# A change to a kernel

A Trainium2 kernel in Tile. Each change is traced through the code before it is run; then its result is given, and at the end why.

## The inputs

From the reference program:

~~~python
D_MODEL = 1024
BATCH = 1
SEQ = 1024
DEPTH = 1
GRID_W = 64
CTX_LEN = 256
N_MOD = 6
MLSTM_HEADS = 4
MLSTM_DQK = 128
MLSTM_DV = 256
MLSTM_CHUNK = 64
CONV_K = 5
DIFF_HEADS = 8
DIFF_HEAD_DIM = 64
Q_BLOCK = 128
ROPE_BASE = 10000.0
ROPE_AXIS_DIM = DIFF_HEAD_DIM // 2
ROPE_FREQS = ROPE_AXIS_DIM // 2
FFN_HIDDEN = -(-8 * D_MODEL // (3 * 256)) * 256
M_QK_W = MLSTM_HEADS * MLSTM_DQK
M_V_W = MLSTM_HEADS * MLSTM_DV
M_GATES = 4 * MLSTM_HEADS
DA_W = DIFF_HEADS * 2 * DIFF_HEAD_DIM
IN_SIZES = (M_QK_W, M_QK_W, M_V_W, M_V_W, M_GATES, DA_W, DA_W, DA_W, D_MODEL, D_MODEL)
IN_WIDTH = sum(IN_SIZES)
IN_SPLIT_POINTS = tuple(int(s) for s in np.cumsum(IN_SIZES)[:-1])
kernel_name = 'hybrid_mlstm_diffattn_dit_block'
_drawn_inputs = setup_inputs
def setup_inputs(seed: int = 0) -> dict:
    key = jax.random.key(seed)
    ks = jax.random.split(key, 32)
    def nrm(k, shape, s):
        return jax.random.normal(k, shape, jnp.float32) * s
    fg_base = jnp.linspace(3.0, 6.0, MLSTM_HEADS, dtype=jnp.float32)[None, :]
    b_gate = jnp.concatenate([
        nrm(ks[9], (DEPTH, MLSTM_HEADS), 0.1),
        fg_base + nrm(ks[10], (DEPTH, MLSTM_HEADS), 0.1),
        nrm(ks[11], (DEPTH, MLSTM_HEADS), 0.1),
        fg_base + nrm(ks[12], (DEPTH, MLSTM_HEADS), 0.1)], axis=-1)
    return {
        'x': nrm(ks[0], (BATCH, SEQ, D_MODEL), 1.0),
        'c': nrm(ks[1], (BATCH, D_MODEL), 1.0),
        'ctx': nrm(ks[2], (BATCH, CTX_LEN, D_MODEL), 1.0),
        'c_ctx': nrm(ks[3], (D_MODEL,), 1.0),
        'w_mod': nrm(ks[4], (DEPTH, D_MODEL, N_MOD * D_MODEL), D_MODEL ** -0.5),
        'b_mod': nrm(ks[5], (DEPTH, N_MOD * D_MODEL), 0.02),
        'norm1': 1.0 + nrm(ks[6], (DEPTH, D_MODEL), 0.02),
        'norm2': 1.0 + nrm(ks[7], (DEPTH, D_MODEL), 0.02),
        'w_in': nrm(ks[8], (DEPTH, D_MODEL, IN_WIDTH), D_MODEL ** -0.5),
        'b_gate': b_gate,
        'conv_w': nrm(ks[13], (DEPTH, CONV_K, 2 * M_QK_W), CONV_K ** -0.5),
        'conv_b': nrm(ks[14], (DEPTH, 2 * M_QK_W), 0.02),
        'mlstm_norm': 1.0 + nrm(ks[15], (DEPTH, M_V_W), 0.02),
        'q_norm': 1.0 + nrm(ks[16], (DEPTH, DIFF_HEAD_DIM), 0.02),
        'k_norm': 1.0 + nrm(ks[17], (DEPTH, DIFF_HEAD_DIM), 0.02),
        'lam_vecs': nrm(ks[18], (DEPTH, 4, DIFF_HEAD_DIM), 0.1),
        'diff_norm': 1.0 + nrm(ks[19], (DEPTH, 2 * DIFF_HEAD_DIM), 0.02),
        'w_branch_a': nrm(ks[20], (DEPTH, M_V_W, D_MODEL), M_V_W ** -0.5),
        'w_branch_b': nrm(ks[21], (DEPTH, DA_W, D_MODEL), DA_W ** -0.5),
        'w_out': nrm(ks[22], (DEPTH, D_MODEL, D_MODEL), D_MODEL ** -0.5),
        'w_ffn_in': nrm(ks[23], (DEPTH, D_MODEL, 2 * FFN_HIDDEN), D_MODEL ** -0.5),
        'w_ffn_out': nrm(ks[24], (DEPTH, FFN_HIDDEN, D_MODEL), FFN_HIDDEN ** -0.5),
    }
def setup_inputs(seed=0):
    import zlib
    import numpy as np
    out = dict(_drawn_inputs(seed))
    spreads = {}
    factors = {'norm1': 8.0,
     'norm2': 11.518,
     'conv_b': 200.0,
     'mlstm_norm': 94.022,
     'q_norm': 8.0,
     'k_norm': 8.0,
     'diff_norm': 80.003}
    for name, (base, spread) in spreads.items():
        noise = np.random.default_rng([zlib.crc32(name.encode()), seed]).standard_normal(out[name].shape)
        drawn = base * np.exp(spread * noise) if base else spread * noise
        out[name] = jnp.asarray(drawn.astype(out[name].dtype))
    for name, factor in factors.items():
        out[name] = (out[name] * factor).astype(out[name].dtype)
    return out
~~~

## The kernel

This version passes the check below. Parts that the changes do not touch are left out, as marked.

~~~python
import heapq
import math
from contextlib import ExitStack
import numpy as np
import concourse.bass as bass
import concourse.tile as tile
from concourse import mybir
F32 = mybir.dt.float32
F32R = mybir.dt.float32r
AF = mybir.ActivationFunctionType
ALU = mybir.AluOpType
AX = mybir.AxisListType
PSUM = bass.MemoryType.PSUM
DRAM = bass.MemoryType.DRAM
P = 128
D = 1024
S = 1024
CT = 256
KK = D // P
NT = S // P
NCT = CT // P
TOK = S + CT
NCH = TOK // P
MH = 4
# ... lines 25 to 29 left out
KEYS = TOK
# ... lines 31 to 45 left out
LB = 1
# ... lines 47 to 56 left out
KO = 1
KB = 1
# ... lines 59 to 66 left out
class Engine:
    def __init__(self, rec, name):
        self._rec, self._name = rec, name
    def __getattr__(self, func):
        return lambda *args, **kw: self._rec.add(self._name, func, args, kw)
class Recorder:
# ... lines 73 to 80 left out
    def clear(self):
        self.ops, self.preds, self.hist = [], [], {}
        self.in_order = 0
    @staticmethod
    def runs(off, dims):
        dims = [(s, c) for s, c in dims if c > 1 and s != 0]
        lo = off + sum(min(0, s * (c - 1)) for s, c in dims)
        hi = off + sum(max(0, s * (c - 1)) for s, c in dims) + 1
        n = 1
        while dims and dims[-1][0] == n:
            n *= dims.pop()[1]
        starts = [off]
        for s, c in dims:
            if s < 0 or len(starts) * c > 32:
                return lo, hi, ((lo, hi),)
            starts = [x + s * k for x in starts for k in range(c)]
        return lo, hi, tuple((x, x + n) for x in starts)
    @staticmethod
    def region(ap):
        dims = ap.ap
        if ap.space == DRAM:
            lo = ap.offset + sum(min(0, s * (n - 1)) for s, n in dims)
            hi = ap.offset + sum(max(0, s * (n - 1)) for s, n in dims) + 1
            return 0, 1, lo, hi, ((lo, hi),)
# ... lines 105 to 114 stand in the diff
        if "out" in kw:
            outs.append(kw["out"])
        else:
            outs.append(aps.pop(0))
        if "accum_out" in kw:
# ... lines 120 to 126 stand in the diff
                h = self.hist.setdefault(ap.name, [])
                keep = []
                shared = ap.space == PSUM
                for e in h:
                    if e[0] < p1 and p0 < e[1] and e[2] < f1 and f0 < e[3] and (
                            (len(runs) == 1 and len(e[6]) == 1)
                            or any(a < d and c < b for a, b in runs for c, d in e[6])):
                        other = shared and (e[5] == i or self.ops[e[5]][0] != eng)
                        if (wr or e[4] or other) and e[5] != i:
                            preds.add(e[5])
                        if wr and p0 <= e[0] and e[1] <= p1 and f0 <= e[2] and e[3] <= f1 and (
                                len(runs) == 1 or runs == e[6]):
                            continue
                    keep.append(e)
                keep.append((p0, p1, f0, f1, wr, i, runs))
# ... lines 142 to 147 stand in the diff
        for s, c in outs[0].ap[1:]:
            n *= c
        n_in = 1
        for s, c in ins[0].ap[1:] if ins else ():
            n_in *= c
        if eng == "tensor":
            if func == "transpose":
                return 0.109
            if ins[0].dtype == F32R and ins[0].shape[0] < P:
                return n / 4800 + 0.003
            if ins[0].dtype == F32R:
                return n / 2400 * (1 if n >= 256 else 4) + 0.003
            if outs[0].shape[0] < P:
                return n / 1200
            return max(n / 600 + 0.005, 0.22)
        if eng == "vector":
# ... lines 164 to 167 left out
            fast = len(wide) <= 1 and all(a.space != PSUM for a in ins + outs) and func != "reduce_max" and func != "reduce_sum"
            return 0.07 + (0.00052 if fast else 0.00104) * n + 0.06 * sum(a.size() == P for a in ins[1:])
        if eng == "scalar":
            return (0.05 if ins[0].space == PSUM else 0.094) + 0.00083 * n + (0.09 if "accum_out" in kw else 0.0) + 0.1 * sum(a.size() == P for a in ins[1:])
        if eng == "gpsimd":
            if func == "dma_start":
                return 1.08
            if func == "tensor_tensor":
                return (0.147 + (0.00211 if n < 1024 else 0.00167) * n) if kw["op"] != ALU.pow else 0.3 + 0.165 * n
            return 0.163 + 0.00083 * n + 0.08 * sum(a.size() == P for a in ins[1:])
        return outs[0].nbytes() / 360e3
    def order(self):
        ops, preds = self.ops, self.preds
        n = len(ops)
        succ = [[] for _ in range(n)]
        left = [len(p) for p in preds]
        for i, p in enumerate(preds):
# ... lines 185 to 190 left out
        taken = set()
# ... lines 192 to 197 left out
        while len(out) < n:
            best = None
            for e in free:
# ... lines 201 to 220 left out
                if best is None or t < best[0]:
                    best = (t, e, i, bool(av))
            t, e, i, from_av = best
            if turn and e == "sync":
                taken.add(turn.pop())
# ... lines 226 to 245 left out
        return [i for _, i in out]
    def flush(self):
        for i in self.order():
            eng, func, args, kw = self.ops[i][:4]
            getattr(getattr(self.nc, eng), func)(*args, **kw)
        self.clear()
class Slots:
    def __init__(self, pool, bufs, psum):
        self.pool, self.bufs, self.psum = pool, bufs, psum
        self.tags = {}
    def tile(self, shape, dtype, name, tag=None, bufs=None, size=0):
        tag = tag or name
        n = 1
        for d in shape[1:]:
            n *= d
        if tag not in self.tags:
            size = -(-n // 512) * 512 if self.psum else -(-max(n, size) // LINE) * LINE
            self.tags[tag] = [[self.pool.tile([P, size], dtype, name=f"{name}{i}", tag=f"{tag}_{i}", bufs=1)
                               for i in range(bufs or self.bufs)], 0, shape[0], n]
        t = self.tags[tag]
        buf = t[0][t[1] % len(t[0])]
        t[1] += 1
        v = buf[0:shape[0], 0:n]
        if len(shape) == 2:
            return v
        names = "abcd"[:len(shape) - 1]
        return v.rearrange("p (" + " ".join(names) + ") -> p " + " ".join(names),
                           **{x: d for x, d in zip(names[1:], shape[2:])})
class Net:
    def __init__(self, tc, a):
        self.tc, self.nc, self.a = tc, Recorder(tc.nc), a
        self.split_on = "gpsimd"
    def pool(self, st, name, bufs=1, space=None, side=None):
        kw = dict(name=name, bufs=1, side=side)
        if space != DRAM:
            kw["reuse_waits"] = "tile"
        if space is not None:
            kw["space"] = space
        p = st.enter_context(self.tc.tile_pool(**kw))
# ... lines 285 to 288 left out
    def split_w(self, pools, key, src, width, group=""):
# ... lines 290 to 298 left out
        hi = wp.tile([P, width], F32R, name="wh", tag=f"wh{group}{width}")
        lo = wp.tile([P, width], F32R, name="wl", tag=f"wl{group}{width}")
        if self.split_on == "scalar":
            nc.scalar.copy(hi, r)
        else:
            nc.gpsimd.tensor_scalar(out=hi, in0=r, scalar1=1.0, scalar2=1.0, op0=ALU.mult, op1=ALU.mult)
        nc.vector.tensor_tensor(out=lo, in0=r, in1=hi.bitcast(F32), op=ALU.subtract)
        return hi, lo
    def line_up(self, st):
        st.enter_context(self.tc.tile_pool(name="pad", bufs=1, side="right")).tile([P, LINE // 2], F32, name="pad")
    def constants(self, st):
        nc, a = self.nc, self.a
        c = self.cst = self.pool(st, "cst")
        self.ident = c.tile([P, P], F32, name="ident")
        nc.sync.dma_start(self.ident, a["k_ident"])
        self.sel = c.tile([P, 2], F32, name="sel")
        nc.sync.dma_start(self.sel, a["k_sel"])
        self.one = c.tile([P, 1], F32, name="one")
# ... lines 317 to 328 left out
    def mod_tile(self, wp, ps, t, bufs=4):
        nc = self.nc
        R = ps.tile([P, 512], F32, name="modR", tag="modR")
        for i in range(4):
            w = wp.tile([P, 2, 512], F32, name="wm", tag="wm", bufs=bufs)
            nc.sync.dma_start(w, self.a["w_mod"][t][:, 2 * i:2 * i + 2, :])
            for k in range(2):
                kk = 2 * i + k
                g = kk % 4
                nc.tensor.matmul(R[32 * g:32 * g + 32, :], self.cpad[:, kk, :], w[:, k, :],
                                 start=(kk < 4), stop=(kk >= 4), skip_group_check=True)
        rs = wp.tile([P, 512], F32, name="modRs", tag="modRs")
        nc.scalar.copy(rs, R)
# ... lines 342 to 349 left out
    def rstd_of(self, pool, ssq, n, count, scale=1.0):
# ... lines 351 to 356 left out
    def phase_norm1(self, wpools):
        nc, a = self.nc, self.a
        with ExitStack() as st:
# ... lines 360 to 364 left out
            self.X = ps.tile([P, 512], F32, name="X", bufs=1)
# ... lines 366 to 369 left out
            def unit(x, t0=0):
                ssq = p.tile([P, 1], F32, name="ssq", tag="ssq")
                nc.scalar.activation(self.XL[:, KK - 2:KK, t0 * P:t0 * P + 512], x.rearrange("p (a b) -> p a b", a=2),
                                     AF.Square, accum_out=ssq)
# ... lines 374 to 376 left out
            def turned(xs, kk):
                pt = ps.tile([P, len(xs) * P], F32, name="pt", tag="pt")
                for t, x in enumerate(xs):
                    nc.tensor.transpose(pt[:, t * P:(t + 1) * P], x[:, kk * P:(kk + 1) * P], self.ident)
# ... lines 381 to 390 left out
            for kk in range(KK):
                nc.scalar.copy(ct[:, kk, :], turned(cr, kk))
            def modulate(half):
                hs = slice(4 * half, 4 * half + 4)
# ... lines 395 to 398 left out
                for kk in range(4 * half, 4 * half + 4):
                    t, hi = ct[:, kk, :], self.CH[:, kk, :]
                    nc.scalar.activation(hi, t, AF.Identity, scale=self.gn[:, kk, 1:2], bias=self.mod[:, kk, 1:2])
                    nc.vector.tensor_scalar(out=t, in0=t, scalar1=self.gn[:, kk, 1:2],
                                            scalar2=self.mod[:, kk, 1:2], op0=ALU.mult, op1=ALU.add)
                    nc.gpsimd.tensor_tensor(out=self.CL[:, kk, :], in0=t, in1=hi.bitcast(F32), op=ALU.subtract)
            for i, m in enumerate((0, 2, 1, 3)):
# ... lines 406 to 418 left out
            for t0 in (0, 4):
# ... lines 420 to 422 left out
                for kk in range(KK):
                    pt = turned(xs, kk)
                    hi = self.XH[:, kk, sl]
# ... lines 426 to 430 left out
            for h in range(AH):
# ... lines 432 to 434 left out
                hd = dict(w=dw[h], B=p.tile([P, 2, CT], F32R, name="Bc", tag="Bc"),
                          V=p.tile([P, NCT, 2 * P], F32R, name="Vc", tag="Vc"))
                fin = [self.attn_proj(ps, p, hd, t, ctx=True) for t in range(NCT)]
# ... lines 438 to 456 left out
    def gates(self, wpools, ps, rows_out, p, qk, wk):
        nc, a, tc = self.nc, self.a, self.tc
        AT, ET = self.AT, self.ET
        wh, wl = self.w_first[0]
# ... lines 461 to 477 left out
        nc.scalar.activation(t1, t1, AF.Exp, scale=-1.0)
        nc.scalar.activation(t1, t1, AF.Ln, bias=1.0)
# ... lines 480 to 519 left out
        nc.scalar.activation(pr[:, 1, :], pr[:, 1, :], AF.Exp)
        t1v = t1.rearrange("p (c s) -> p c s", c=NCH)
        nc.vector.tensor_tensor(out=t1v, in0=av, in1=ML.unsqueeze(2).to_broadcast([R, NCH, P]), op=ALU.subtract)
        nc.scalar.activation(W1[R:P, :], t1, AF.Exp)
        em = bf
        nc.vector.tensor_tensor(out=em, in0=bf, in1=Mf, op=ALU.add)
        nc.scalar.activation(em, em, AF.Exp, scale=-1.0)
# ... lines 527 to 531 left out
        for c in range(NCH):
            pt = ps.tile([P, P], F32, name="gpt", tag="tr")
            nc.tensor.transpose(pt, W1[:, c * P:(c + 1) * P], self.ident)
            nc.vector.tensor_copy(AT[:, c, :, :], pt.rearrange("p (g r) -> p g r", g=4)[:, :, 0:4])
            pt2 = ps.tile([P, R], F32, name="gpt2", tag="tr")
            nc.tensor.transpose(pt2, em[:, c * P:(c + 1) * P], self.ident[0:R, 0:R])
            nc.vector.tensor_copy(ET[:, c, :, :], pt2.rearrange("p (g r) -> p g r", g=2)[:, :, 0:4])
    def qk_conv(self, wpools, ps, work, h, which, out):
        nc, a = self.nc, self.a
        ci = which * MH + h
        wh, wl = self.split_w(wpools, "qk", a["w_qk"][h, which], 1024, "o" if ci == MH and KO else "")
        whv, wlv = wh.rearrange("p (k m) -> p k m", k=KK), wl.rearrange("p (k m) -> p k m", k=KK)
        wpair = [(whv[:, kk, :], wlv[:, kk, :]) for kk in range(KK)]
        for T, ctx, dest in out:
            pre = work.tile([P, T + 4], F32, name="pre", tag="pre")
            nc.vector.memset(pre[:, 0:2], 0.0)
            nc.vector.memset(pre[:, T + 2:T + 4], 0.0)
            for t0 in range(0, T, 512):
                n = min(512, T)
                pj = ps.tile([P, n], F32, name="pj", tag="pj")
                self.mm3(pj, wpair, self.xpairs(t0, n, ctx))
                nc.scalar.copy(pre[:, 2 + t0:2 + t0 + n], pj)
            acc = dest
            cw = self.convw
            nc.vector.tensor_scalar(out=acc, in0=pre[:, 0:T], scalar1=cw[:, ci, 0:1], scalar2=cw[:, ci, 5:6],
                                    op0=ALU.mult, op1=ALU.add)
            for k in range(1, CONV):
                nc.vector.scalar_tensor_tensor(out=acc, in0=pre[:, k:k + T], scalar=cw[:, ci, k:k + 1], in1=acc,
                                               op0=ALU.mult, op1=ALU.add)
            nc.scalar.activation(pre[:, 0:T], dest, AF.Tanh)
            nc.vector.scalar_tensor_tensor(out=dest, in0=pre[:, 0:T], scalar=1.0, in1=dest, op0=ALU.add, op1=ALU.mult)
    def phase_mlstm(self, wpools, hA_d):
        nc, a = self.nc, self.a
        with ExitStack() as st:
            c = self.pool(st, "mc", side="right")
            self.AT = c.tile([P, NCH, 4, 4], F32, name="AT")
            self.ET = c.tile([P, NCH, 2, 4], F32, name="ET")
            self.PR = c.tile([P, 8, 2 * NCH], F32, name="PR")
# ... lines 570 to 575 left out
            rows = {"M": dr.tile([8, TOK], F32, name="Md"), "pr": dr.tile([8, 2 * NCH], F32, name="prd")}
# ... lines 577 to 591 left out
            for h in range(MH):
                v = self.mlstm_values(wpools, ps, j, slots, h) if h == 0 else None
                qT = qk.tile([P, S], F32, name="qT", tag="qT")
                kT = qk.tile([P, TOK], F32, name="kT", tag="kT")
                self.qk_conv(wpools, ps, wk, h, 1, [(CT, True, kT[:, 0:CT]), (S, False, kT[:, CT:TOK])])
                self.qk_conv(wpools, ps, wk, h, 0, [(S, False, qT)])
# ... lines 598 to 603 left out
            for _ in range(NG1):
                next(self.gates_left)
            nc.rank = 0.0
    def proj256(self, wpools, src, group=""):
        out = []
        for half in range(2):
            wh, wl = self.split_w(wpools, "v", src[half], 1024, group)
            whv, wlv = wh.rearrange("p (k m) -> p k m", k=4), wl.rearrange("p (k m) -> p k m", k=4)
            out += [(whv[:, kk, :], wlv[:, kk, :]) for kk in range(4)]
        return out
    def mlstm_values(self, wpools, ps, j, slots, h):
        nc, a = self.nc, self.a
        wv = self.proj256(wpools, a["w_v"][h]) if h else self.w_first[1]
        v = [None] * NCH
        order = [0, 1, 2, 9, 3, 8, 4, 7, 5, 6]
        for n in order:
# ... lines 620 to 623 left out
            vh, vl = v[n] = slots.pop(0)
            eng, r = nc.vector, pj
            if h == 0:
                eng, r = nc.gpsimd, j.tile([P, DV], F32, name="vr", tag="so", bufs=OB)
                nc.scalar.copy(r, pj)
            nc.scalar.copy(vh[:, 0:DV], pj)
            eng.tensor_tensor(out=vl[:, 0:DV], in0=r, in1=vh[:, 0:DV].bitcast(F32), op=ALU.subtract)
        slots += [v[n] for n in (0, 1, 5, 6, 4, 7, 3, 8, 2, 9)]
        return v
    def mlstm_head(self, wpools, ps, wk, v, j, h, qT, kT, rows, maskd, hA_d):
# ... lines 634 to 640 left out
        seq = [[0, 1] + list(range(2, NCH)), [1, 0] + list(range(NCH - 1, 1, -1))]
        C = [None, None]
        done = set()
        for s in range(NCH):
            for d in range(2):
                n = seq[d][s]
                r = d * 4 + h
                tok = slice(n * P, (n + 1) * P)
                if n >= NCT:
                    t = n - NCT
                    jt = slice(t * P, (t + 1) * P)
# ... lines 652 to 654 left out
                    nc.vector.scalar_tensor_tensor(out=z, in0=Mb, scalar=self.AT[:, n, d, h:h + 1], in1=maskd[:, d, :],
                                                   op0=ALU.subtract, op1=ALU.max)
                    nc.scalar.activation(z, z, AF.Exp, scale=-1.0)
                    nc.scalar.activation(Mb, Mb, AF.Exp, scale=-1.0, bias=self.PR[:, r, n:n + 1])
                    nc.vector.scalar_tensor_tensor(out=Mb, in0=Mb, scalar=sc, in1=qT[:, jt], op0=ALU.mult, op1=ALU.mult)
                    qi = self.parts(j, Mb, f"qi{d}")
                    if n not in done:
                        pS = ps.tile([P, P], F32, name="pS", tag="S", bufs=1)
                        nc.tensor.matmul(pS, kT[:, tok], qT[:, jt], start=True, stop=True)
                        nc.scalar.activation(sq[:, t, :], pS, AF.Copy, scale=sc)
# ... lines 665 to 672 left out
                    if n not in done:
                        done.add(n)
                        nc.scalar.activation(hs[:, t, :], pn[:, 0:DV], AF.Copy, scale=den)
# ... lines 676 to 679 left out
                if s < NCH - 1:
                    pk = ps.tile([P, P], F32, name="pk", tag="tr")
                    nc.tensor.transpose(pk, kT[:, tok], self.ident)
                    kw = [j.tile([P, P], F32R, name="kw", tag=f"kw{x}{d}", bufs=KB) for x in "hl"]
                    wk_n = self.AT[:, n, 2 + d, h:h + 1]
                    nc.scalar.activation(kw[0], pk, AF.Copy, scale=wk_n)
                    nc.vector.scalar_tensor_tensor(out=kw[1], in0=pk, scalar=wk_n, in1=kw[0].bitcast(F32),
                                                   op0=ALU.mult, op1=ALU.subtract)
                    pC = ps.tile([P, DV + 2], F32, name="pC", tag="pC", bufs=1)
                    self.mm3(pC, [kw], [v[n]])
                    if C[d] is None:
                        Cn = j.tile([P, DV + 2], F32, name="Cn", tag=f"C{d}", bufs=1)
                        nc.vector.tensor_copy(Cn, pC)
                    else:
                        Cn = C[d][0]
                        nc.vector.scalar_tensor_tensor(out=Cn, in0=Cn, scalar=self.PR[:, r, NCH + n:NCH + n + 1],
                                                       in1=pC, op0=ALU.mult, op1=ALU.add)
                    C[d] = Cn, None
                    if seq[d][s + 1] >= NCT:
                        Cp = [j.tile([P, DV + 2], F32R, name="Cp", tag=f"C{x}{d}", bufs=1) for x in "hl"]
                        nc.scalar.copy(Cp[0], Cn)
                        nc.gpsimd.tensor_tensor(out=Cp[1], in0=Cn, in1=Cp[0].bitcast(F32), op=ALU.subtract)
                        C[d] = Cn, Cp
    def parts(self, j, x, tag):
        nc = self.nc
        hi = j.tile([P, P], F32R, name="hi", tag=tag + "h", bufs=HB2)
        lo = j.tile([P, P], F32R, name="lo", tag=tag + "l", bufs=LB)
        nc.scalar.copy(hi, x)
        nc.gpsimd.tensor_tensor(out=lo, in0=x, in1=hi.bitcast(F32), op=ALU.subtract)
        return hi, lo
    def mlstm_out(self, ps, wk, j, h, t, wo, hs, mn, hA_d):
# ... lines 711 to 714 left out
        nc.scalar.activation(so, po, AF.Tanh, scale=0.5)
# ... lines 716 to 719 left out
        nc.scalar.activation(jk, hs[:, t, :], AF.Square, accum_out=ssq)
# ... lines 721 to 723 left out
        for m in range(2):
            nc.tensor.transpose(pt[:, m, :], so[:, m * P:(m + 1) * P], self.ident)
        stg = j.tile([P, 2, P], F32, name="stg", tag="stg")
        nc.scalar.copy(stg, pt)
        nc.sync.dma_start(hA_d[2 * h:2 * h + 2, :, t * P:(t + 1) * P].rearrange("m p s -> p m s"), stg)
    def attn_constants(self, st):
# ... lines 730 to 732 left out
        self.ac = dict(dn=dn, nlam=nlam)
    def attn_tables(self, qk, t):
# ... lines 735 to 749 left out
        lv = t.tile([P, 4, HD], F32, name="lv", tag="pre", size=S + 4)
# ... lines 751 to 755 left out
        nc.vector.reduce_sum(l2, pr, axis=AX.X)
        nc.scalar.activation(l2, l2, AF.Exp)
        nc.vector.tensor_tensor(out=nlam, in0=l2[:, 1:2], in1=l2[:, 0:1], op=ALU.subtract)
        nc.vector.tensor_scalar(out=nlam, in0=nlam, scalar1=-LAM_INIT, scalar2=None, op0=ALU.add)
    def phase_attn(self, hA_d, hB_d):
        nc, a = self.nc, self.a
        with ExitStack() as st:
# ... lines 763 to 768 left out
            raw = self.pool(wst, "araw", side="right", bufs=2)
            wp = self.pool(wst, "aw", side="right", bufs=4)
            fp = self.pool(wst, "af", side="right", bufs=1)
            self.ps = ps
            self.X = ps.tile([P, 512], F32, name="X")
            self.gate_pools = fp, fp, fp, ps, "pp"
            fill = {"gate": self.gates_left, "mod": self.mod_fill(lambda: (fp, ps, "pp"))}
            def filler(kind, rank):
                nc.rank = rank
                next(fill[kind], None)
            nc.rank = -3.0
            heads = {0: self.attn_head(kv, 0)}
            self.split_on = "scalar"
            heads[0]["w"] = self.attn_weights((raw, wp), 0)
            self.split_on = "gpsimd"
# ... lines 784 to 792 stand in the diff
            lag()
            nc.rank = -1.5
            nextw = self.attn_weights((raw, wp), 1)
            for i in range(NG2):
                filler("gate", -1.0)
            G = AH * NT
            nc.rank = -2.0
            q = self.attn_query(j, heads[0], 0)
            cur = self.attn_scores(j, heads[0], q)
            q = self.attn_query(j, heads[0], 1)
            tail = lag = None
            for g in range(G):
                h, qt = divmod(g, NT)
                if qt == 0 and h + 1 < AH:
                    nc.rank = g + 0.4
                    heads[h + 1] = self.attn_head(kv, h + 1)
                    heads[h + 1]["w"] = nextw
                    todo = list(range(NT))
                nex = None
                if g + 1 < G:
                    hd = heads[(g + 1) // NT]
                    nc.rank = g + RK[0]
                    nex = self.attn_scores(j, hd, q)
                if g + 2 < G:
                    nc.rank = g + RK[2]
                    q = self.attn_query(j, heads[(g + 2) // NT], (g + 2) % NT)
                nc.rank = g + RK[3]
                fin = self.attn_values(j, heads[h], h, qt, cur, hB_d)
# ... lines 821 to 823 left out
                tail = fin
                if h + 1 < AH:
                    for _ in range(PROJ[qt]):
                        nc.rank = g + RK[5]
                        fin = self.attn_proj(ps, j, heads[h + 1], todo.pop(0))
                        if lag:
                            lag()
                        lag = fin
# ... lines 832 to 834 left out
                    for _ in range(MODS[qt]):
# ... lines 836 to 840 left out
                    for _ in range(GATE[qt]):
                        filler("gate", g + RK[6])
                else:
                    for _ in range(BR[qt]):
                        filler("branch", g + BRK)
                cur = nex
                if g == G - NT - 1:
                    for f in fill.values():
                        for _ in f:
# ... lines 850 to 856 left out
                    self.merge_pools(wst, ps, "pp", 3, 3)
# ... lines 858 to 865 left out
    def mod_fill(self, pools):
        nc, a = self.nc, self.a
        todo = []
        def column():
            u, acc = todo.pop(0)
# ... lines 871 to 874 left out
        for u in range(16, 48):
# ... lines 876 to 880 left out
            nc.vector.reduce_sum(acc, w.rearrange("p k m -> p m k"), axis=AX.X)
# ... lines 882 to 886 left out
        fp, ps, tag = pools()
        nc.vector.scalar_tensor_tensor(out=self.gn[:, :, 2], in0=self.mod[:, 32:40, 0], scalar=1.0,
                                       in1=self.cols[:, 56:64], op0=ALU.add, op1=ALU.mult)
        for gi, u0 in ((0, 16), (1, 40)):
            pt = ps.tile([KK, P], F32, name="mpt", tag=tag)
            nc.tensor.transpose(pt, self.mod[:, u0:u0 + KK, 0], self.ident)
            gr = fp.tile([KK, P], F32, name="mgr", tag="macc")
            nc.scalar.copy(gr, pt)
            nc.sync.dma_start(self.g_d[gi].rearrange("(k m) -> k m", k=KK), gr)
        yield
    def gate_fill(self):
        nc, a = self.nc, self.a
        for which, src in enumerate((a["w_ga"], a["w_gb"])):
            for m in range(KK):
                w = self.kpairs(self.split_w(self.gate_pools[:2], "ga", src[m], 1024))
                for half in range(2):
# ... lines 903 to 906 left out
                    nc.scalar.activation(tg, pg, AF.Tanh, scale=0.5)
# ... lines 908 to 913 left out
    def attn_head(self, kv, h):
        hd = dict(
            B=kv.tile([P, 2, KEYS], F32R, name="B", tag="B"),
            V=kv.tile([P, NCH, 2 * P], F32R, name="V", tag="V"),
            RQ=kv.tile([P, NT, P], F32, name="RQ", tag="RQ", bufs=1),
            rq=kv.tile([P, NT, 2], F32, name="rq", tag="rq", bufs=1))
        self.nc.gpsimd.dma_start(hd["B"][:, :, S:KEYS], self.Bc_d[h])
        self.nc.gpsimd.dma_start(hd["V"][:, NT:NCH, :], self.Vc_d[h])
        return hd
# ... lines 923 to 927 left out
    def attn_proj(self, ps, j, hd, t, ctx=False, pp=None):
# ... lines 929 to 931 left out
        if pp is None:
            pp = ps.tile([P, 384], F32, name="pp", tag="pp")
        self.mm3(pp[:, o:384], self.xpairs(t * P, P, ctx), hd["w"])
        V = hd["V"]
        nc.scalar.copy(V[:, t, 0:P], pp[:, 256:384])
        nc.vector.tensor_tensor(out=V[:, t, P:2 * P], in0=pp[:, 256:384], in1=V[:, t, 0:P].bitcast(F32), op=ALU.subtract)
        g0 = o // HD
        qk = j.tile([P, 4, HD], F32, name="qk", tag="qk")
        nc.scalar.copy(qk[:, g0:4, :], pp[:, o:256].rearrange("p (g f) -> p g f", f=HD))
# ... lines 941 to 943 left out
        nc.vector.reduce_sum(ssq[:, g0:4], sq[:, g0:4, :], axis=AX.X)
# ... lines 945 to 947 left out
        two = lambda x: x.unsqueeze(2).to_broadcast([P, 2, 2, HD])
        grp = lambda x: x.rearrange("p (w s) f -> p w s f", w=2)
        if not ctx:
            C2, S2 = self.ac["C2"], self.ac["S2"]
            nc.gpsimd.tensor_scalar(out=hd["rq"][:, t, :], in0=rs[:, 0:2], scalar1=HD ** -0.5, scalar2=1.0,
                                    op0=ALU.mult, op1=ALU.mult)
            qs = j.tile([P, 4, HD], F32, name="qs", tag="qs", bufs=1)
            nc.scalar.copy(qs.rearrange("p g (a b f) -> p (g a) b f", a=2, b=2)[:, :, ::-1, :],
# ... lines 956 to 958 left out
            nc.gpsimd.tensor_tensor(out=hd["RQ"][:, t, :].rearrange("p (g f) -> p g f", g=2), in0=qk[:, 0:2, :],
                                    in1=qs[:, 0:2, :], op=ALU.add)
            nc.gpsimd.tensor_tensor(out=qk[:, 2:4, :], in0=qk[:, 2:4, :], in1=qs[:, 2:4, :], op=ALU.add)
        else:
            nc.gpsimd.tensor_tensor(out=qk[:, 2:4, :], in0=qk[:, 2:4, :],
                                    in1=self.ac["kg"].unsqueeze(1).to_broadcast([P, 2, HD]), op=ALU.mult)
        def finish():
            kd = j.tile([P, 2, 2, HD], F32, name="kd", tag="kd", bufs=1)
            for s in range(2):
                nc.scalar.activation(kd[:, s, :, :], qk[:, 2 + s, :].unsqueeze(1).to_broadcast([P, 2, HD]), AF.Copy,
                                     scale=rs[:, 2 + s:3 + s])
            pk = self.X[:, 256:512].rearrange("p (s m) -> p s m", s=2)
            for s in range(2):
                nc.tensor.transpose(pk[:, s, :], kd[:, s, :, :].rearrange("p a f -> p (a f)"), self.ident)
            B = hd["B"][:, :, t * P:(t + 1) * P]
            nc.scalar.copy(B, pk)
# ... lines 975 to 997 stand in the diff
        for s in range(2):
            nc.gpsimd.tensor_scalar(out=qd[:, s], in0=hd["RQ"][:, qt, s * HD:(s + 1) * HD].unsqueeze(1)
                                    .to_broadcast([P, 2, HD]), scalar1=hd["rq"][:, qt, s:s + 1], scalar2=1.0,
                                    op0=ALU.mult, op1=ALU.mult)
        pq = self.X[:, 256:512].rearrange("p (s m) -> p s m", s=2)
        for s in range(2):
            nc.tensor.transpose(pq[:, s, :], qd[:, s, :, :].rearrange("p a f -> p (a f)"), self.ident)
        Ah = j.tile([P, 2, P], F32R, name="Ah", tag="Ah")
        Al = j.tile([P, 2, P], F32R, name="Al", tag="Al")
# ... lines 1007 to 1022 stand in the diff
        w = cur["e"]
        nc.vector.scalar_tensor_tensor(out=w, in0=e2, scalar=cf, in1=w, op0=ALU.mult, op1=ALU.add)
        return cur
    def attn_values(self, j, hd, h, qt, cur, hB_d):
# ... lines 1027 to 1039 stand in the diff
                                 stop=(half == 1 and k == NCH - 1))
        o = j.tile([P, P], F32, name="o", tag="o")
        nc.scalar.copy(o, po[:, P:2 * P])
        nc.vector.tensor_tensor(out=o, in0=po[:, 0:P], in1=o, op=ALU.add)
        jk = j.tile([P, 4, HD], F32, name="sq", tag="sq", bufs=1).rearrange("p g f -> p (g f)")[:, 0:P]
        ssq = j.tile([P, 1], F32, name="ossq", tag="ossq")
        nc.scalar.activation(jk, o, AF.Square, accum_out=ssq)
        z1 = cur["z"]
        ez = j.tile([P, 1], F32, name="ez", tag="ez")
        nc.vector.tensor_scalar(out=ez, in0=z1, scalar1=z1, scalar2=EPS, op0=ALU.mult, op1=ALU.mult)
        r = j.tile([P, 1], F32, name="orr", tag="orr")
        nc.vector.scalar_tensor_tensor(out=r, in0=ssq, scalar=1.0 / P, in1=ez, op0=ALU.mult, op1=ALU.add)
        nc.gpsimd.tensor_tensor(out=r, in0=r, in1=self.phalf[:, 0:1], op=ALU.pow)
        nc.gpsimd.tensor_scalar(out=o, in0=o, scalar1=r, scalar2=1.0, op0=ALU.mult, op1=ALU.mult)
        def finish():
            pt = self.X[:, 0:P]
            nc.tensor.transpose(pt, o, self.ident)
            stg = j.tile([P, P], F32, name="ostg", tag="ostg")
            nc.scalar.activation(stg, pt, AF.Copy, scale=self.ac["dn"])
# ... lines 1059 to 1063 left out
    def load_h(self, pool, src, kk, eng):
        nc = self.nc
        r = self.mp[0].tile([P, S], F32, name="hraw", tag="wr1024")
        nc.sync.dma_start(r, src[kk])
        hi = pool.tile([P, S], F32R, name="hh", tag=f"hh{kk}")
        lo = pool.tile([P, S], F32R, name="hl", tag=f"hl{kk}")
        nc.scalar.copy(hi, r)
        eng.tensor_tensor(out=lo, in0=r, in1=hi.bitcast(F32), op=ALU.subtract)
        return hi, lo
# ... lines 1073 to 1095 left out
    def phase_merge(self, st, hB_d):
# ... lines 1097 to 1099 left out
        with ExitStack() as st2:
# ... lines 1101 to 1103 left out
            for _ in self.fill["branch"]:
# ... lines 1105 to 1115 left out
            for m in range(KK):
                w = self.kpairs(self.split_w((raw, wp), "m", a["w_b"][m], 1024) if m >= 2 else wb[m])
                for half in range(2):
# ... lines 1119 to 1127 left out
                    hi = yh[:, half, m // 4, m % 4, :]
                    nc.scalar.activation(hi, ya, AF.Copy, scale=0.5)
                    nc.vector.scalar_tensor_tensor(out=yl[:, half, m // 4, m % 4, :], in0=ya, scalar=0.5,
                                                   in1=hi.bitcast(F32), op0=ALU.mult, op1=ALU.subtract)
# ... lines 1132 to 1138 left out
    def phase_out(self, yh, yl, w0, fw):
        nc, a = self.nc, self.a
        with ExitStack() as st:
# ... lines 1142 to 1154 left out
            def half_tile(t, half):
                hs = slice(half * 512, half * 512 + 512)
# ... lines 1157 to 1161 left out
            for i in range(NT + lead):
# ... lines 1163 to 1173 left out
                nc.scalar.activation(jk, x1[t], AF.Square, accum_out=ssq)
# ... lines 1175 to 1179 left out
                for k4 in range(0, KK, 4):
                    pt = ps.tile([P, 4, P], F32, name="pt2", tag="pt2")
                    xt = j.tile([P, 4, P], F32, name="xt2", tag="xt2")
                    for k in range(4):
                        nc.tensor.transpose(pt[:, k, :], jk[:, (k4 + k) * P:(k4 + k + 1) * P], self.ident)
# ... lines 1185 to 1187 left out
                    hi, lo = (y[:, t // 4, k4 // 4, :, (t % 4) * P:(t % 4 + 1) * P] for y in (yh, yl))
                    nc.scalar.copy(hi, xt)
                    nc.vector.tensor_tensor(out=lo, in0=xt, in1=hi.bitcast(F32), op=ALU.subtract)
    def half_pair(self, fw):
        return [fw.tile([P, 4, P], F32R, name=f"fw{x}", tag=f"fw{x}") for x in "hl"]
    def split_half(self, fw, src, neg=False):
# ... lines 1194 to 1196 left out
        if neg:
            nc.scalar.activation(h, r, AF.Copy, scale=-1.0)
            nc.vector.scalar_tensor_tensor(out=l, in0=r, scalar=-1.0, in1=h.bitcast(F32), op0=ALU.mult, op1=ALU.subtract)
        else:
            nc.scalar.copy(h, r)
            nc.vector.tensor_tensor(out=l, in0=r, in1=h.bitcast(F32), op=ALU.subtract)
# ... lines 1203 to 1210 left out
    def ffn_plain(self, hid, t, xh, xl, ps, bufs, sa, uo):
# ... lines 1212 to 1216 left out
        pb = ps.tile([P, 512], F32, name="pb", tag="B", bufs=bufs)
# ... lines 1218 to 1220 left out
    def phase_ffn_in(self, xh, xl, fw, est):
# ... lines 1222 to 1229 left out
        def split(dst, src):
            nc.scalar.copy(dst[0], src)
            nc.vector.tensor_tensor(out=dst[1], in0=src, in1=dst[0].bitcast(F32), op=ALU.subtract)
        def combine(ps, j):
            t4 = [ps.tile([P, 512], F32, name="t4", tag="CD"[i % 2]) for i in range(4)]
            for i in range(4):
                b = [j.tile([P, 512], F32, name="xs", tag=("p1", "u2")[n // 2]) for n in range(4)]
                for n, x in enumerate((X11, X12, X21, X22)):
# ... lines 1238 to 1240 left out
                nc.vector.tensor_tensor(out=b11, in0=b12, in1=b11, op=ALU.subtract)
                nc.gpsimd.tensor_tensor(out=b12, in0=b22, in1=b12, op=ALU.subtract)
                nc.vector.tensor_tensor(out=b22, in0=b22, in1=b11, op=ALU.subtract)
                nc.vector.tensor_tensor(out=t4[i], in0=b22, in1=b21, op=ALU.subtract)
# ... lines 1245 to 1249 left out
        def seven(hid, raw, ps, j):
# ... lines 1251 to 1255 left out
            nc.gpsimd.tensor_tensor(out=s2, in0=s1, in1=a11, op=ALU.subtract)
            nc.gpsimd.tensor_tensor(out=a21, in0=a11, in1=a21, op=ALU.subtract)
            nc.gpsimd.tensor_tensor(out=s4, in0=a12, in1=s2, op=ALU.subtract)
            uo = j.tile([P, S], F32, name="uo", tag="uo")
            bank = lambda n: ps.tile([P, 512], F32, name="p" + n.lower(), tag=n)
            keep = lambda n, **kw: j.tile([P, 512], F32, name=n, tag=n, **kw)
            pA, pB, pC, pD = bank("A"), bank("B"), bank("C"), bank("D")
            self.mm3(pA, self.split_half(fw, a11), X11)
            p1 = keep("p1")
            nc.scalar.copy(p1, pA)
# ... lines 1266 to 1268 left out
            self.mm3(pA, self.split_half(fw, a12), X21, first=False, skip_group_check=True)
# ... lines 1270 to 1276 left out
            nc.scalar.copy(p5, pC)
            nc.gpsimd.tensor_tensor(out=u3, in0=u3, in1=p5, op=ALU.add)
            self.mm3(pD, self.split_half(fw, a22, neg=True), T4, first=False, skip_group_check=True)
# ... lines 1280 to 1282 left out
            self.mm3(pC, self.split_half(fw, s4), X22, first=False, skip_group_check=True)
# ... lines 1284 to 1291 left out
        with ExitStack() as st:
# ... lines 1293 to 1295 left out
            for hid, t in ((0, 1), (1, 0), (1, 1)):
                self.ffn_plain(hid, t, xh, xl, ps, 2, j.tile([P, 512], F32, name="sa", tag="sa"),
                               j.tile([P, 512], F32, name="uh", tag="uo", size=S))
# ... lines 1299 to 1306 left out
    def phase_ffn_out(self, out):
# ... lines 1308 to 1310 left out
        with ExitStack() as st:
# ... lines 1312 to 1319 left out
            for pi, np_ in enumerate(parts):
# ... lines 1321 to 1329 left out
                for t in range(NT):
# ... lines 1331 to 1334 left out
                    for half in range(2):
# ... lines 1336 to 1344 left out
                        last = pi == len(parts) - 1
# ... lines 1346 to 1397 left out
    row = np.repeat(np.arange(rows, dtype=np.float32), 64)
# ... lines 1399 to 1415 left out
def arrange(inputs):
# ... lines 1417 to 1437 left out
    A["convw"] = np.concatenate([f["conv_w"][0].T.reshape(8, P, CONV), f["conv_b"][0].reshape(8, P, 1)],
                                axis=2).transpose(1, 0, 2)
# ... lines 1440 to 1476 left out
~~~

## The check

Each version is built for the chip and then run in the instruction-level simulator with its race detector on. The run must end, and the outputs must be finite and agree with the reference within bounds. A version can fail by a data race, a semaphore race, a deadlock, NaN or inf, wrong values, a read of memory that it has not written, or a refusal by the build. The simulator fills memory that was never written with NaN and refuses most reads of bytes that still belong to an earlier tile. Tile gives a tile its slot at its first write; tiles of one tag take their slots in the order in which the code first writes them, while other ready work may be reordered; a deadlock over slots is found when the kernel is built.

## Change 1, to the kernel above

~~~diff
--- before.py
+++ after.py
@@ -105,10 +105,13 @@
         p0 = ap.start_partition()
         row = dims[0][0]
         off = ap.offset - p0 * row
+        r = Recorder.runs(off, dims[1:])
         if ap.space == PSUM:
-            return 0, P, 0, 4096, ((0, 4096),)
-        return (p0, p0 + dims[0][1]) + Recorder.runs(off, dims[1:])
+            lo, hi = r[0] // 512 * 512, -(-r[1] // 512) * 512
+            return 0, P, lo, hi, ((lo, hi),)
+        return (p0, p0 + dims[0][1]) + r
     def add(self, eng, func, args, kw):
+        after = kw.pop("after", None)
         aps = [v for v in args if isinstance(v, bass.AP)]
         named = [k for k in kw if isinstance(kw[k], bass.AP)]
         outs = []
@@ -120,7 +123,7 @@
             outs.append(kw["accum_out"])
         ins = aps + [kw[k] for k in named if k not in ("out", "accum_out")]
         i = len(self.ops)
-        preds = set()
+        preds = set() if after is None else {after}
         for wr, group in ((False, ins), (True, outs)):
             for ap in group:
                 p0, p1, f0, f1, runs = self.region(ap)
@@ -142,6 +145,7 @@
                 self.hist[ap.name] = keep
         self.ops.append((eng, func, args, kw, self.rank, self.cost(eng, func, outs, ins, kw)))
         self.preds.append(preds)
+        return i
     @staticmethod
     def cost(eng, func, outs, ins, kw):
         n = 1
@@ -784,9 +788,11 @@
             nc.sync.dma_start(cs2, self.cs_d)
             self.ac.update(C2=cs2[:, 0], S2=cs2[:, 1])
             lag = None
+            S = ps.tile([P, 2 * KEYS], F32, name="S", tag="S")
             for t in range(NT):
                 nc.rank = -3.0
-                fin = self.attn_proj(ps, j, heads[0], t, pp=None if t % 3 == 0 else self.big())
+                fin = self.attn_proj(ps, j, heads[0], t,
+                                     pp=None if t % 4 == 0 else S[:, t % 4 * 512:t % 4 * 512 + 384])
                 if lag:
                     lag()
                 lag = fin
@@ -975,23 +981,6 @@
             for s, r in ((0, slice(64, 128)), (1, slice(0, 64))):
                 nc.vector.tensor_tensor(out=B[r, s], in0=pk[r, s], in1=B[r, s].bitcast(F32), op=ALU.subtract)
         return finish
-    def qk_products(self, Sc, q, B):
-        nc = self.nc
-        chunks = [(c, min(512, KEYS - c)) for c in range(0, KEYS, 512)]
-        for s in range(2):
-            for c, n in chunks:
-                nc.tensor.matmul(Sc[s][:, c:c + n], q[0][:, s, :], B[:, s, c:c + n], start=True, stop=False)
-        for c, n in chunks:
-            for s in range(2):
-                r = slice(64 * s, 64 * s + 64)
-                nc.tensor.matmul(Sc[s][:, c:c + n], q[1][r, s, :], B[r, s, c:c + n], start=False, stop=True)
-    def soft_exp(self, j, Sc, out, s):
-        nc = self.nc
-        nb = j.tile([P, 1], F32, name="nb", tag=f"nb{s}")
-        nc.vector.reduce_max(nb, Sc, axis=AX.X, negate=True)
-        zz = j.tile([P, 1], F32, name="zz", tag=f"zz{s}")
-        nc.scalar.activation(out, Sc, AF.Exp, bias=nb, scale=1.0, accum_out=zz)
-        return zz
     def attn_query(self, j, hd, qt):
         nc = self.nc
         qd = j.tile([P, 2, 2, HD], F32, name="qd", tag="qd", bufs=1)
@@ -1007,16 +996,34 @@
         nc.scalar.copy(Ah, pq)
         nc.vector.tensor_tensor(out=Al, in0=pq, in1=Ah.bitcast(F32), op=ALU.subtract)
         return Ah, Al
-    def big(self):
-        return self.ps.tile([P, 3 * 512], F32, name="T", tag="T", bufs=2)[:, 0:KEYS]
+    def scores(self):
+        self.S = self.ps.tile([P, 2 * KEYS], F32, name="S", tag="S")
+        return [self.S[:, s * KEYS:(s + 1) * KEYS] for s in range(2)]
     def attn_scores(self, j, hd, q):
-        nc = self.nc
-        Sc = [self.big() for _ in range(2)]
-        self.qk_products(Sc, q, hd["B"])
+        nc, B = self.nc, hd["B"]
+        S = self.scores()
+        chunks = [[(0, 512), (512, 512), (1024, 256)], [(256, 512), (768, 512), (0, 256)]]
+        last = None
+        for s in range(2):
+            for c, n in chunks[s]:
+                last = nc.tensor.matmul(S[s][:, c:c + n], q[0][:, s, :], B[:, s, c:c + n], start=(s, n) != (1, 256),
+                                        stop=False, skip_group_check=n == 256, after=last if (s, n) == (1, 256) else None)
+        for s in range(2):
+            c, n = chunks[s][2]
+            last = nc.tensor.matmul(S[s][:, c:c + n], q[1][:, s, :], B[:, s, c:c + n], start=False, stop=True,
+                                    skip_group_check=True, after=last)
+        for i in range(2):
+            for s in range(2):
+                r, (c, n) = slice(64 * s, 64 * s + 64), chunks[s][i]
+                nc.tensor.matmul(S[s][:, c:c + n], q[1][r, s, :], B[r, s, c:c + n], start=False, stop=True, after=last)
+        nb = j.tile([P, 2], F32, name="nb", tag="nb")
+        nc.vector.reduce_max(nb, self.S.rearrange("p (s k) -> p s k", s=2), axis=AX.X, negate=True)
         e = j.tile([P, KEYS], F32, name="e", tag="e")
-        cur = dict(e=e, z=self.soft_exp(j, Sc[0], e, 0))
         e2 = j.tile([P, KEYS], F32, name="e2", tag="e2", bufs=1)
-        z2 = self.soft_exp(j, Sc[1], e2, 1)
+        z = [j.tile([P, 1], F32, name="zz", tag=f"zz{s}") for s in range(2)]
+        for s, x in enumerate((e, e2)):
+            nc.scalar.activation(x, S[s], AF.Exp, bias=nb[:, s:s + 1], scale=1.0, accum_out=z[s])
+        cur, z2 = dict(e=e, z=z[0]), z[1]
         cf = j.tile([P, 1], F32, name="cf", tag="cf")
         nc.vector.reciprocal(cf, z2)
         nc.vector.tensor_scalar(out=cf, in0=cf, scalar1=cur["z"], scalar2=self.ac["nlam"], op0=ALU.mult, op1=ALU.mult)
@@ -1027,13 +1034,15 @@
         nc = self.nc
         w = cur["e"]
         po = self.X[:, 0:256]
-        T = self.big()
-        for k in range(NCH):
-            nc.tensor.transpose(T[:, k * P:(k + 1) * P], w[:, k * P:(k + 1) * P], self.ident)
         wh = j.tile([P, KEYS], F32R, name="wTh", tag="wTh", bufs=1)
         wl = j.tile([P, KEYS], F32R, name="wTl", tag="wTl", bufs=1)
-        nc.scalar.copy(wh, T)
-        nc.vector.tensor_tensor(out=wl, in0=T, in1=wh.bitcast(F32), op=ALU.subtract)
+        for c in range(0, KEYS, 512):
+            n = min(512, KEYS - c)
+            T = self.ps.tile([P, n], F32, name="T", tag="T")
+            for k in range(0, n, P):
+                nc.tensor.transpose(T[:, k:k + P], w[:, c + k:c + k + P], self.ident)
+            nc.scalar.copy(wh[:, c:c + n], T)
+            nc.vector.tensor_tensor(out=wl[:, c:c + n], in0=T, in1=wh[:, c:c + n].bitcast(F32), op=ALU.subtract)
         for half, x in enumerate((wh, wl)):
             for k in range(NCH):
                 nc.tensor.matmul(po, x[:, k * P:(k + 1) * P], hd["V"][:, k, :], start=(half == 0 and k == 0),
~~~

### Trace

1. Hunks in order.
 - `region`: a PSUM access is recorded as the whole banks it touches, not the whole tile.
 - `add`: takes an `after` index, seeds `preds` with it and returns `i`.
 - `phase_attn`: a PSUM tile `S` of 2560 columns; projections use slices of it.
 - `qk_products` and `soft_exp` go.
 - `big` becomes `scores`. `attn_scores` packs two score rows of 1280 in one tile, with one `reduce_max` into `nb` [P, 2].
 - `attn_values`: `T` is one bank, in three chunks.

2. PSUM space. Before, `T` took 2 slots of 3 banks, plus `X` and `pp`: 6 + 1 + 1 = 8. `X` is made without `bufs`, so a pool default of 2 would have overflowed; the default is 1. After: `S` is 2560/512 = 5 banks, `T` 1, `X` 1, `pp` 1, total 8. `T` is first made with n = 512, so the final n = 256 slices `buf[0:128, 0:256]`. It fits exactly.

3. `region`. `r = Recorder.runs(off, dims[1:])` gives lo and hi; lo is rounded down and hi up to 512. Trips: `S[1][:, 0:256]` is columns 1280..1536, giving 1024..1536. `S[0]` read by Exp is 0..1280, giving 0..1536. `S[1]` is 1280..2560, giving 1024..2560. `X[:, 256:512]` gives 0..512, so the two halves of `X` still order each other. All partitions stay covered. A broadcast step of 0 is dropped and a negative step is in lo and hi. Two accesses to one bank of one tile still overlap in the history, so the loosening frees only different banks, which the Trainium skill's PSUM page says do not collide.

4. `after`. It is popped before `named` is formed and never reaches the instruction. The `Engine` lambda returns what `add` returns, so `last` is an index into `ops`. The printed part of `add` does not flush, so the index stays valid inside `attn_scores`. It always names an earlier operation, so it cannot close a cycle in `order`. `preds` is a set, so a repeated edge counts once.

5. Bank layout by hand. For s = 0, chunks (0,512), (512,512), (1024,256) occupy banks 0, 1 and the low half of bank 2. For s = 1, base 1280: (256,512) is 1536..2048, bank 3; (768,512) is 2048..2560, bank 4; (0,256) is 1280..1536, the high half of bank 2. No matmul crosses a bank, and each row's 1280 keys are covered once.

6. Does the shared bank 2 keep its sums? Row 0's matmul has `start=True`; row 1's gives `(1, 256) != (1, 256)`, so `start=False`. By the Trainium skill's PSUM page, a first matmul clears the bits of the whole bank on the quadrants written, here all four, and a later one without the flag overwrites where the bit is clear. So row 1 overwrites columns 1280..1536, even over old projection data or old scores whose bits had been set. The two low products then find set bits and add.

7. Could row 1's matmul be placed before row 0's clearing one? Its `after` names the previous call, (1, 768, 512), not row 0's (1024, 256). That edge alone would not suffice. However both writes have region 1024..1536 in one tile, so `if (wr or e[4] or other) and e[5] != i: preds.add(e[5])` adds the missing edge. The low products of bank 2 are chained in the same way. TensorE completes matmuls in program order by the skill, so issue order is enough here. Whether Tile could itself reorder ready matmuls afterward is not shown; both need the same `q[0]` and are emitted in that order, and `X` already holds a long `po` group beside transposes in the same bank, which needs the same kept order.

8. Row tiles. The skill warns that two row tiles may not write one bank together. The half-height low products use rows 0..63 for s = 0 and 64..127 for s = 1. For i = 0 they hit banks 0 and 3, for i = 1 banks 1 and 4: never one bank from both. In bank 2 both low products use `q[1][:, s, :]`, all 128 rows. `after=last` puts the half-height ones behind these.

9. Values of that full-height product. `finish` leaves in `B[:, 0]` high parts on rows 0..63 and the residual on 64..127, and the reverse in `B[:, 1]`. `q[1]` is written on all 128 rows by `out=Al, in0=pq`. The full product adds low times low besides low times high: a minute, more exact term. The other chunks keep only low times high, as before.

10. Group flags. The four full banks open with `start=True, stop=False` and close with `stop=True` on the same columns. Every 256-wide matmul carries `skip_group_check`: in the first loop by `n == 256`, in the second by True. Legal.

11. Softmax reads. `reduce_max` reads 2 × 1280 contiguous columns and reduces the innermost axis to [P, 2], the form already used by `reduce_sum(ssq[:, g0:4], ...)`. All ten matmuls that precede it overlap its region. It has one PSUM input. Each Exp takes `bias=nb[:, s:s + 1]`, written by that reduction, and its own `zz`. `e`, `e2`, `z` and `z2` all have writers before `cf` and the final combination. `nb` is one small tile in place of two, so SBUF does not grow materially.

12. Next trip's reuse: by the recorder's regions, the g+1 scores may write bank 0 while the second Exp still reads banks 2 to 4. By them bank 0 is free once the first Exp ended. Row 0's write to bank 2 is ordered behind the second Exp, region 1024..2560, and Tile also serializes two engines on one bank of a tensor. No collision and no overwrite.

13. Projections into `S`. t = 0 and 4 use `pp`; t = 1, 2, 3 use 512..896, 1024..1408, 1536..1920; t = 7 uses 1536..1920 again. Each 384 columns lie in one bank. The readers of t = 3 precede the writers of t = 7 through the history. The later scores use the same buffer, since `tags["S"]` holds one, so they too are ordered behind them.

14. The name `S` becomes local in `phase_attn`, hiding the constant 1024. No printed line of that function uses the constant; `S:KEYS` is in `attn_head` and `size=S + 4` in `attn_tables`. Lines 763 to 768 and the later gaps are left out, so this cannot be closed further. Likewise no printed line still calls `big`, `qk_products` or `soft_exp`.

15. `attn_values`. Chunks c = 0, 512, 1024 have n = 512, 512, 256, with 4, 4 and 2 transposes into columns 0..n of `T`. Then the scalar copy writes `wh[:, c:c + n]` and the subtraction writes the matching `wl`. The next chunk's transposes wait for both readers of the single bank. The ten slices of `wh` and `wl` are all written before the `po` matmuls read them. One buffer with earlier readers only cannot form a waiting cycle.

16. Weighing. The riskiest new access is row 1's flagless matmul into bank 2; it is closed by the bank-rounded region together with the whole-bank clear of row 0's `start=True`. What remains is the hidden use of `S` in unseen lines, without printed support. The forecast is that the version passes.

Verdict before the run: it passes the check (chance of passing: 86 in 100).

### Result

The version passed the check. It also gave the right result on a Trainium2 chip.

## Why change 1 passed

A near version failed with a data race:

~~~text
PsumBankConflict: PSUM bank conflict (core 0): PE WRITE(S0_6604) and the earlier PE WRITE(S0_6604) both use PSUM bank 3, partitions 0-31, and nothing orders them: the earlier instruction is PE instruction #4025 and engine PE is only synchronized with PE instructions through #4012. PSUM collision: two Tensor Engine matmuls from different row tiles (stationary operands at SBUF partitions 0 and 64, tiling mode 64x128) write the same PSUM bank quadrant (partitions 0-127 and 0-127) without ordering. The PE array runs different row tiles of one tiling mode concurrently; on trn2 this is NRT error 1004 (PSUM_COLLISION) at 4 or more fp32 columns per matmul and silently wrong sums at 1-2 columns.
[cut]
~~~

From that version to this one:

~~~diff
--- before.py
+++ after.py
@@ -1009,9 +1009,12 @@
                 last = nc.tensor.matmul(S[s][:, c:c + n], q[0][:, s, :], B[:, s, c:c + n], start=(s, n) != (1, 256),
                                         stop=False, skip_group_check=n == 256, after=last if (s, n) == (1, 256) else None)
-        for both in zip(*chunks):
-            for s, (c, n) in enumerate(both):
-                r = slice(64 * s, 64 * s + 64)
-                nc.tensor.matmul(S[s][:, c:c + n], q[1][r, s, :], B[r, s, c:c + n], start=False, stop=True,
-                                 skip_group_check=n == 256, after=last)
+        for s in range(2):
+            c, n = chunks[s][2]
+            last = nc.tensor.matmul(S[s][:, c:c + n], q[1][:, s, :], B[:, s, c:c + n], start=False, stop=True,
+                                    skip_group_check=True, after=last)
+        for i in range(2):
+            for s in range(2):
+                r, (c, n) = slice(64 * s, 64 * s + 64), chunks[s][i]
+                nc.tensor.matmul(S[s][:, c:c + n], q[1][r, s, :], B[r, s, c:c + n], start=False, stop=True, after=last)
         nb = j.tile([P, 2], F32, name="nb", tag="nb")
         nc.vector.reduce_max(nb, self.S.rearrange("p (s k) -> p s k", s=2), axis=AX.X, negate=True)
~~~

The place most easily broken is the PSUM bank that both score rows share. Row 0's chunk `(1024, 256)` and row 1's chunk `(0, 256)` are `S` columns 1024..1280 and 1280..1536, both in bank 2 of the tile.

The near version gave every low product a half-height stationary operand, `q[1][r, s, :]` with `r = slice(64 * s, 64 * s + 64)`. Its third pair therefore wrote that one bank from rows 0..63 and rows 64..127. The message names exactly this: operands at SBUF partitions 0 and 64, mode 64x128, one bank, no ordering. It does not name the chunks, but only this pair puts both row tiles in one bank: the other pairs use banks 0 and 3, then 1 and 4. Its bank 3 is thus likely a physical number.

The rule is in the message and the PSUM page: TensorE queue order does not order different row tiles of one tiling mode that write the same bank quadrant, so `after=last` could not help there. This version writes the shared bank with `q[1][:, s, :]`, 128 rows, so no two row tiles meet in it; `after=last` puts the half-height products behind. The sums hold because row 0's `start=True` clears the bank's bits and row 1's flagless write is issued later.

The trace in hindsight. The forecast was right, and step 8 holds the deciding reason, with steps 6 and 7 for the accumulation. Step 16 named row 1's flagless matmul as the riskiest access; the near version, whose score loop of high products is not changed by the diff, failed instead at the low products of that bank, by their row tiles. Step 11 is false in "All ten matmuls that precede it": the score loops issue 6 high, 2 full-height low and 4 half-height low products, 12 in all; the ordering before `reduce_max` stands. Step 2 inferred the pool default of 1 and step 14 rested on left-out lines; the passing build and run settle that the space fits and that the local name `S` does no harm there. Step 7's doubt about later reordering did not show in the simulator, and the chip's right result agrees.

To carry over. When two score rows are packed so that their tail chunks share a PSUM bank, list for each bank which SBUF rows feed each matmul's stationary operand: two different row tiles of one tiling mode must not write the same bank quadrant on queue order alone.
